# A change to a kernel

A Trainium2 kernel in raw Bass. Each change is traced through the code before it is run; then its result is given, and at the end why.

## The inputs

From the reference program:

~~~python
D_MODEL = 1024
BATCH = 1
SEQ = 512
DEPTH = 2
GRID_W = 64
CTX_LEN = 256
EPS = 1e-6
FOURIER_HEADS = 4
FOURIER_HEAD_DIM = D_MODEL // 8
FOURIER_WIDTH = FOURIER_HEADS * FOURIER_HEAD_DIM
HEAD_DIM = 64
N_Q_HEADS = (D_MODEL // 2) // HEAD_DIM
N_KV_HEADS = 2
GQA_GROUP = N_Q_HEADS // N_KV_HEADS
ATTN_WIDTH = N_Q_HEADS * HEAD_DIM
KV_WIDTH = N_KV_HEADS * HEAD_DIM
Q_END = FOURIER_WIDTH + ATTN_WIDTH
IN_WIDTH = Q_END + 2 * KV_WIDTH
MIX_WIDTH = FOURIER_WIDTH + ATTN_WIDTH
WINDOW = 128
BLOCK = 128
ROPE_THETA = 10000.0
POOL_WINDOWS = (2, 4, 8, 16)
POOL_GROUP = D_MODEL // len(POOL_WINDOWS)
FFN_HIDDEN = ((-(-8 * D_MODEL // 3)) + 255) // 256 * 256
N_EVEN = (DEPTH + 1) // 2
N_ODD = DEPTH // 2
DEPTH_2 = 1
MEM_LEN = 256
NSA_HEADS = 8
NSA_KV_HEADS = 2
NSA_GROUP = NSA_HEADS // NSA_KV_HEADS
SB_HEADS = 8
MIX_WIDTH_2 = (NSA_HEADS + SB_HEADS) * HEAD_DIM
CMP_LEN = 32
CMP_STRIDE = 16
CMP_HIDDEN = 256
SEL_BLOCK = 64
SEL_TOPK = 16
WINDOW_2 = 512
Q_BLOCK = 128
def setup_inputs(seed=0):
    out = dict(first_inputs(seed))
    for name, value in second_inputs(seed + 1).items():
        if name != "x":
            out[name + "_2"] = value
    return out
def setup_inputs(seed=0):
    import zlib
    import numpy as np
    out = dict(_drawn_inputs(seed))
    spreads = {}
    factors = {'ctx': 3.263,
     'norm_mix_g': 3.261,
     'attn_sink': 64.0,
     'nsa_q_norm_2': 8.0,
     'nsa_kc_norm_2': 8.0,
     'nsa_ks_norm_2': 8.0,
     'nsa_kw_norm_2': 8.0,
     'cmp_pos_k_2': 8.0,
     'cmp_pos_v_2': 3.285,
     'mem_x_norm_2': 8.0,
     'mem_kv_norm_2': 8.0,
     'mem_q_norm_2': 8.0,
     'mem_k_norm_2': 8.0,
     'ffn2_norm_2': 3.237}
    for name, (base, spread) in spreads.items():
        noise = np.random.default_rng([zlib.crc32(name.encode()), seed]).standard_normal(out[name].shape)
        drawn = base * np.exp(spread * noise) if base else spread * noise
        out[name] = __import__('jax').numpy.asarray(drawn.astype(out[name].dtype))
    for name, factor in factors.items():
        out[name] = (out[name] * factor).astype(out[name].dtype)
    return out
~~~

## The kernel

This version passes the check below. Parts that the changes do not touch are left out, as marked.

~~~python
from contextlib import ExitStack
import numpy as np
import concourse.bass as bass
from concourse import mybir
ALU = mybir.AluOpType
ACT = mybir.ActivationFunctionType
AXX = mybir.AxisListType.X
F32 = mybir.dt.float32
F32R = mybir.dt.float32r
BF16 = mybir.dt.bfloat16
I32 = mybir.dt.int32
P = 128
T = 512
NC = 8
# ... lines 15 to 17 left out
LC = 256
NCMP = 31
# ... lines 20 to 24 left out
for _n, _w in (("c", 8), ("cc", 8), ("ab0", 48), ("ab1", 48), ("gm0", 8), ("gm1", 8), ("gf0", 8), ("gf1", 8),
               ("pscale", 8), ("fin", 8), ("n1", 8), ("mixg", 8), ("memx", 8), ("memkv", 8), ("n2", 8),
               ("gq", 1), ("gkc", 1), ("gks", 1), ("gkw", 1), ("gmq", 1), ("gmk", 1), ("sink", 8),
               ("pek", 32), ("pev", 32)):
# ... lines 29 to 36 stand in the diff
NB1C = 1664 + 1024
BAND = [0, 388, 780, 1180]
NBAND = 1180 + 416
B2C = {"rot": 0, "tri": 128, "neg1": 256, "sb01": 384}
NB2C = 512
class Signal:
    def __init__(self, sem, table):
        self.sem, self.value, self.table, self.known = sem, 0, table, bool(table)
    def _raise(self, by, keys):
        self.value += by
# ... lines 47 to 49 left out
        return self.sem, by
    def up(self, *keys):
        return self._raise(1, keys)
    def landed(self, *keys):
        return self._raise(16, keys)
# ... lines 55 to 58 left out
        self.kind, self.src, self.tag = kind, src, tag
        self.kc, self.cols = src.shape[1], src.shape[2]
# ... lines 61 to 65 left out
        src = A["ada_w"][layer, k * 256:(k + 1) * 256, j * 1024:(j + 1) * 1024]
# ... lines 67 to 74 left out
    for _ in range(6):
# ... lines 76 to 114 left out
        self.scores, self.masks, self.values = scores, masks, values
# ... lines 116 to 120 left out
def program(nc, A, out, tables):
    ctx = ExitStack()
    with ctx:
        def signal(name):
            return Signal(ctx.enter_context(nc.semaphore(name)), tables.setdefault(name, {}))
        MM, ST, SC, PT, AO = (signal(n) for n in ("pe_product", "pe_statistic", "pe_scores", "pe_turned", "pe_attended"))
        WHI, AX, AE, EX, AF = (signal(n) for n in ("act_weight_hi", "act_split", "act_copied", "act_exp", "act_function"))
        WLO, VX, VE, VS, VA, VF = (signal(n) for n in ("dve_weight_lo", "dve_split", "dve_copied", "dve_softmax",
                                                       "dve_modulation", "dve_result"))
# ... lines 130 to 137 stand in the diff
            return ctx.enter_context(nc.sbuf_tensor(name, shape, dt, side="right"))
        ps = ctx.enter_context(nc.psum_tensor("ps", [P, 8 * 512], F32))
        pb = [ps[:, i * 512:(i + 1) * 512] for i in range(8)]
        xh = sb("xh", [P, NC, T], F32R)
# ... lines 142 to 148 left out
        cst = sbr("cst", [P, NCST])
# ... lines 150 to 156 left out
        tmp = [sbr(f"tmp{i}", [P, 512]) for i in range(4)]
# ... lines 158 to 164 left out
        mh = sb("mh", [P, NC, LC], F32R, first)
        ml = sb("ml", [P, NC, LC], F32R, first)
        part = ExitStack()
# ... lines 168 to 174 left out
        part = ExitStack()
# ... lines 176 to 178 left out
        qT = sb("qT", [P, 4, T], F32, part)
        folded = sb("folded", [P, 4, T], F32, part)
        kT = sb("kT", [P, T], F32, part)
        kTs = sb("kTs", [P, T], F32, part)
        kcT = sb("kcT", [P, LC], F32, part)
        kcTs = sb("kcTs", [P, LC], F32, part)
# ... lines 185 to 190 stand in the diff
        part.close()
        first.close()
        hidden, gained = {}, {}
        for f in (1, 2, 3, 4):
            part = ExitStack()
            if f == 2:
                mixed = sb("mixed", [P, 4, D], F32, part)
                band = sb("band", [P, NBAND], F32, part)
# ... lines 199 to 203 left out
        w2c = acc[:, 0:512].rearrange("p (z c n) -> p z c n", z=2, c=2)
        b2c = acc[:, 512:1024]
        C2S2 = sb("C2S2", [P, 1280], F32, second)
        C2, S2 = C2S2[:, 0:T], C2S2[:, T:2 * T]
        q2 = sb("q2", [P, 4, T], F32, second)
        ksT = sb("ksT", [P, 2, T], F32, second)
        kwT = sb("kwT", [P, 2, T], F32, second)
# ... lines 211 to 219 left out
        part = ExitStack()
        kcr = sb("kcr", [P, 2, T], F32, part)
        kb = sb("kb", [P, 16, 2 * NCMP], F32, part)
        kbh = sb("kbh", [P, 16, 2 * NCMP], F32R, part)
        kbl = sb("kbl", [P, 16, 2 * NCMP], F32R, part)
        rsm = sb("rsm", [P, T], F32, part)
# ... lines 226 to 231 stand in the diff
        pt2 = sb("pt2", [P, 2, 4 * T], F32, part)
        part.close()
        second.close()
        part = ExitStack()
# ... lines 236 to 248 left out
        ident = cst[:, 0:128]
# ... lines 250 to 255 left out
        def b1(name, w=128, o=0):
            return b1c[:, B1C[name] + o:B1C[name] + o + w]
        def b2(name, w=128):
# ... lines 259 to 264 left out
        before = {c: chunks[i - 1] for i, c in enumerate(chunks) if i}
# ... lines 266 to 282 left out
        def dve_units(e, u):
            while at["dve"] <= u:
# ... lines 285 to 291 left out
                elif units[i].kind == "ada":
                    layer, j, k = units[i].tag
                    e.wait_ge(*RAW[i % 2][i])
                    for kk in range(2):
                        w = r[:, kk * 1024:(kk + 1) * 1024]
                        col = sc[:, 2 * k + kk, 0:1]
                        if 2 * k + kk == 0:
# ... lines 299 to 301 left out
                            e.tensor_scalar(acc[:, :], w, col, None, ALU.mult).then_inc(*VA.up((i, kk)))
                        else:
                            e.wait_ge(*VA[(i, 0) if kk else (max(p for p in range(i) if units[p].kind == "ada"), 1)])
                            e.scalar_tensor_tensor(out=acc[:, :], in0=w, scalar=col, in1=acc[:, :], op0=ALU.mult,
                                                   op1=ALU.add).then_inc(*VA.up((i, kk), *([i, ("sum", layer, j, k)] if kk else [])))
# ... lines 307 to 342 left out
        def pe_modulation(e, layer, j, bank=7):
# ... lines 344 to 349 left out
        def dve_modulation(e, layer, j, bank=7):
# ... lines 351 to 370 left out
        def pe_proj(e, bank, u, col, src_h, src_l, stage=None, nk=NC, k0=0, start=True, stop=True, n=T, kw=0):
            hi, lo = halves(u)
            for k in range(nk):
                if stage is not None:
                    split_ready(e, stage, k0 + k)
                m = mm3(e, pb[bank][:, 0:n], hi[:, kw + k, col:col + P], lo[:, kw + k, col:col + P], src_h[:, k0 + k, 0:n],
                        src_l[:, k0 + k, 0:n], start and k == 0, stop and k == nk - 1)
            return m
# ... lines 379 to 397 left out
        def pe_sums(e, key, src, heads, n, at=0):
# ... lines 399 to 403 left out
        def act_root(e, key, i, heads, n, mean, at=0):
# ... lines 405 to 407 left out
            e.activation(hs[0:w, i, 0:nb * heads], pb[7][0:w, at:at + nb * heads], ACT.Sqrt,
                         bias=cst[0:w, CST["eps"]:CST["eps"] + 1], scale=1.0 / mean).then_inc(*AF.up(("root", key)))
        def dve_token_term(e, stage):
            e.wait_ge(*(AF["root", stage] if stage == 3 else ST["sums", stage]))
            e.tensor_scalar(eh, pb[7][:, 0:4], EPS / D, EPS * EPS, ALU.mult, ALU.add).then_inc(*VF.up(("token term", stage)))
        def dve_head_mean(e, key, i, stage):
            e.wait_ge(*ST["sums", key])
            e.wait_ge(*VF["token term", stage])
            e.scalar_tensor_tensor(out=hs[:, i, :].rearrange("p (b h) -> p b h", h=2),
                                   in0=pb[7][:, 8 * i:8 * i + 8].rearrange("p (b h) -> p b h", h=2), scalar=1.0 / 64,
                                   in1=eh.unsqueeze(2).broadcast_to([P, 4, 2]), op0=ALU.mult, op1=ALU.add).then_inc(
# ... lines 419 to 432 left out
        def pe_spread(e, key, i, heads, n, bank, o=0):
# ... lines 434 to 441 left out
        def act_squares(e, key, src, n, ready, tmp_free, ssum_free):
            e.wait_ge(*ready)
# ... lines 444 to 454 left out
        def dve_squares(e, key, n):
            for c in range(1, NC):
# ... lines 457 to 459 left out
                e.tensor_tensor(ssum[:, 0:n], ssum[:, 0:n], tmp[2 + c % 2][:, 0:n], ALU.add).then_inc(*VF.up(("square", key, c)))
# ... lines 461 to 468 left out
        def dve_norm(e, key, src, n, factor, shift, dh, dl, bank):
            def scaled(c):
                if c > 2:
                    e.wait_ge(*VX[key, c - 3])
                e.scalar_tensor_tensor(out=tmp[c % 3][:, 0:n], in0=src[:, c, 0:n], scalar=factor(c), in1=pb[bank][:, 0:n],
                                       op0=ALU.mult, op1=ALU.mult).then_inc(*VF.up(("scaled", key, c)))
# ... lines 475 to 488 left out
        def dve_factors(e, o, g, src, j, key):
            e.scalar_tensor_tensor(out=cf[:, o:o + 8], in0=src[:, j * 8:j * 8 + 8], scalar=1.0, in1=v_(g, 0, 8), op0=ALU.add,
                                   op1=ALU.mult).then_inc(*VF.up(("factors", key)))
        def dve_head_scaled(e, key, src, gain, n, bank=6):
            e.wait_ge(*ST["spread", key])
            e.scalar_tensor_tensor(out=src, in0=src, scalar=gain, in1=pb[bank][:, 0:n], op0=ALU.mult,
                                   op1=ALU.mult).then_inc(*VF.up(("normed", key)))
        def pe_head_spread(e, key, i, n, bank=6):
            e.wait_ge(*VF["inverse", key])
            pe_spread(e, key, i, 2, n, bank)
        def pe_rope(e, key, rot, src, n=T, bank=5):
            e.matmul(pb[bank][:, 0:n], rot, src, start=True, stop=True).then_inc(*ST.up(("rot", key)))
        def dve_rope(e, key, i, src, cos, sin, scale, n=T, bank=5):
            e.wait_ge(*ST["rot", key])
            e.scalar_tensor_tensor(out=tmp[i][:, 0:n], in0=pb[bank][:, 0:n], scalar=scale, in1=sin, op0=ALU.mult,
                                   op1=ALU.mult).then_inc(*VF.up(("rotated", key)))
            e.scalar_tensor_tensor(out=src, in0=src, scalar=scale, in1=cos, op0=ALU.mult, op1=ALU.mult).then_inc(
# ... lines 506 to 511 stand in the diff
            return [(J.k0 + i, J.groups[i]) for i in range(len(J.groups))]
        def turned(J, k):
            return (VE if k % 2 else AE)[J.name, "turn", k]
        def pe_scores(e, J, ready={}):
            masked = [x[0] for x in J.masks]
            for g0 in range(0, J.heads, 2):
                pair = (g0, g0 + 1)
                if g0 in ready:
                    e.wait_ge(*ready[g0])
# ... lines 521 to 537 left out
        def dve_max(e, J):
            for g in range(J.heads):
# ... lines 540 to 543 left out
                else:
                    e.tensor_reduce(m, ps[:, o:o + J.width], AXX, ALU.max).then_inc(*VS.up((J.name, "raw max", J.n, g)))
                    e.wait_ge(*VS[J.name, "raw max", J.n, g])
                    e.tensor_scalar(m, m, J.sink[:, g:g + 1], -1.0, ALU.max, ALU.mult).then_inc(
# ... lines 548 to 559 left out
        def dve_scale(e, J):
            nh = J.heads
            rs, es = sm[:, J.par, 4:4 + nh], sm[:, J.par, 8:8 + nh]
            if J.sink is not None:
                e.wait_ge(*EX[J.name, "sink", J.n, nh - 1])
                e.tensor_tensor(rs, rs, es, ALU.add).then_inc(*VS.up((J.name, "sum", J.n)))
# ... lines 566 to 570 left out
            if J.gate is not None:
                e.tensor_tensor(rs, rs, J.gate, ALU.mult).then_inc(*VS.up((J.name, "gated", J.n)))
                e.wait_ge(*VS[J.name, "gated", J.n])
            if J.valid is not None:
                e.tensor_scalar(rs, rs, J.valid, None, ALU.mult).then_inc(*VS.up((J.name, "valid", J.n)))
                e.wait_ge(*VS[J.name, "valid", J.n])
            eye = ident.unsqueeze(1).broadcast_to([P, nh, P])
            e.tensor_tensor(diagonal(J), eye, rs.unsqueeze(2).broadcast_to([P, nh, P]), ALU.mult).then_inc(
# ... lines 579 to 647 left out
        def act_split_x(e, key, c, gain, dh=xh):
            e.activation(dh[:, c, :], xT[:, c, :], ACT.Identity, scale=gain).then_inc(*AX.up((key, c)))
        def dve_split_x(e, key, c, gain, dh=xh, dl=xl):
# ... lines 651 to 722 left out
        def dve_first(e, j):
            e.wait_ge(*MM["first turned", j])
            for z, dst in ((0, ada[0]), (1, adac)):
                e.tensor_tensor(dst[:, 8 * j:8 * j + 8].rearrange("p (h c) -> p h c", h=2),
                                pb[4 - j][:, 0:16].rearrange("p (c h z) -> p z h c", c=4, h=2)[:, z],
                                v_("ab0", 8 * j, 8).rearrange("p (h c) -> p h c", h=2), ALU.add).then_inc(
                                    *VF.up(("first", j, z)))
        def dve_prologue(e):
# ... lines 731 to 733 left out
            e.wait_ge(*LAND["consts"]["cst"])
# ... lines 735 to 755 left out
        def dve_context(e):
            dve_inverse(e, "ctx", 0, 1, LC)
            e.wait_ge(*LAND["masks"]["masks"])
            e.tensor_copy(bcs[:, :], bst[:, :]).then_inc(*VF.up("masks"))
            e.wait_ge(*VF["factors", "ctx"])
# ... lines 761 to 770 left out
        def pe_first_turned(e, j):
            pick = cst[:, CST["pick"]:CST["pick"] + 4]
# ... lines 773 to 777 left out
        def pe_prologue(e):
            e.wait_ge(*LAND["consts"]["cst"])
            e.wait_ge(*VF["square", "mem", 7])
# ... lines 781 to 783 left out
            e.wait_ge(*VF["inverse", "mem"])
# ... lines 785 to 787 left out
            pe_proj(e, 0, 0, 0, mh, ml, "mem", n=LC).then_inc(*MM.up(("km", 0)))
            pe_proj(e, 1, 0, P, mh, ml, n=LC).then_inc(*MM.up(("km", 1), ("w", 0)))
            e.wait_ge(*WLO[1])
            pe_proj_tok(e, 2, 1, 0, 256, mh, ml, 0).then_inc(*MM.up(("vm", 0)))
# ... lines 792 to 796 left out
            pe_proj_tok(e, 0, 1, 0, 256, mh, ml, 1).then_inc(*MM.up(("vm", 1), ("w", 1)))
# ... lines 798 to 806 left out
            e.wait_ge(*VF["normed", ("km", 0)])
# ... lines 808 to 811 left out
        def pe_context_sums(e):
            e.wait_ge(*VF["square", "ctx", 7])
            pe_sums(e, "ctx", ssum, 1, LC)
        def pe_context_spread(e):
            e.wait_ge(*VF["inverse", "ctx"])
            pe_spread(e, "ctx", 0, 1, LC, 6)
        def pe_mix_in(e):
            for n in range(4):
# ... lines 820 to 824 left out
                for cc in range(2):
                    c = 2 * n + cc
                    if c == 4:
                        pe_context_sums(e)
                    if c == 5:
                        pe_context_spread(e)
# ... lines 831 to 853 stand in the diff
            for n in range(4):
                u = of["in", n]
                if n:
# ... lines 857 to 859 left out
                for cc in range(2):
                    c = 2 * n + cc
                    if c == 5:
                        act_norm(e, "ctx", mh, LC, lambda c: adac[:, c:c + 1])
                    e.wait_ge(*MM["in", c])
                    e.copy(fT[:, c, :] if c < 4 else qT[:, c - 4, :], pb[c % 4]).then_inc(*AE.up(("in", c)))
            for key, dst, src in (("k", kT[:, :], pb[0]), ("kc", kcT[:, :], pb[1][:, 0:LC]),
# ... lines 867 to 869 left out
        def dve_fold(e, n):
# ... lines 871 to 873 left out
            e.tensor_tensor(y[:, :, 0:256], x[:, :, 0:256], x[:, :, 256:512], ALU.subtract).then_inc(*VF.up(("odd quarters", n)))
            e.wait_ge(*VF["odd quarters", n])
            e.tensor_tensor(x[:, :, 0:256], x[:, :, 0:256], x[:, :, 256:512], ALU.add).then_inc(*VF.up(("sums", n)))
# ... lines 877 to 882 stand in the diff
                if n == 2:
                    dve_context(e)
# ... lines 885 to 894 stand in the diff
            e.wait_ge(*AE["in", "kc"])
            e.dma_start(kcTs[0:64], kcT[64:128]).then_inc(*LAND["kcTs"].landed("low"))
            e.dma_start(kcTs[64:128], kcT[0:64]).then_inc(*LAND["kcTs"].landed("kcTs"))
# ... lines 898 to 902 left out
        def pe_values(e, key, src, n, bank):
            for b in range(n // P):
                m = e.transpose(pb[bank][:, b * P:(b + 1) * P], src[:, b * P:(b + 1) * P], ident)
            m.then_inc(*ST.up(("turned", key)))
        def pe_over_dims(e, c):
            if c % 2 == 0:
                e.wait_ge(*VF["folded", c // 2])
            for tb in range(4):
                if c == 0 and tb == 0:
                    e.wait_ge(*VF["rotated", "k"])
# ... lines 913 to 923 left out
        def pe_fourier(e):
# ... lines 925 to 929 left out
            for c in range(4):
                if c < 3:
                    pe_over_dims(e, c + 1)
                if c == 1:
                    e.wait_ge(*AE["in", "kc"])
# ... lines 935 to 937 left out
                if c == 3:
                    e.wait_ge(*LAND["kTs"]["kTs"])
                    e.wait_ge(*LAND["kcTs"]["kcTs"])
# ... lines 941 to 983 left out
        def first_jobs():
            jobs, k = [], 0
            for i in range(4):
                nb = [b for b in (i - 1, i, i + 1) if 0 <= b < 4]
                m = len(nb)
                for j in range(2):
                    for h2 in range(2):
                        def scores(g, i=i, j=j, h2=h2, nb=nb, m=m):
                            h = 4 * j + 2 * h2 + g
                            r = slice((h % 2) * 64, (h % 2) * 64 + 64)
                            kk, kc = (kT, kcT) if h % 2 == j else (kTs, kcTs)
# ... lines 995 to 997 left out
                        masks = [(n * P, P, b_("prev") if b < i else b_("diag")) for n, b in enumerate(nb) if b != i]
# ... lines 999 to 1315 left out
                    e.tensor_tensor(t, pb[2 + cc], t, ALU.mult).then_inc(*VF.up(("up", f, i)))
# ... lines 1317 to 1454 left out
        def pool_squares(e, stage, parts, n=NC - 1):
            for c in range(1, n):
                e.wait_ge(*AF["square", stage, c])
                if c > 1:
                    e.wait_ge(*GP["square", stage, c - 1])
                e.tensor_tensor(ssum[:, :], ssum[:, :], parts[c % 2], ALU.add).then_inc(*GP.up(("square", stage, c)))
        def act_both(e, c):
# ... lines 1462 to 1465 left out
            e.activation(dst, xT[:, c, :], ACT.Square, scale=v_("fin", c)).then_inc(*AF.up(("ss2", c)))
            act_split_x(e, "n3", c, cf[:, c:c + 1])
        def dve_both(e, c):
            if c:
# ... lines 1470 to 1472 left out
                e.tensor_tensor(ss2, ss2, tmp[c % 2][:, :], ALU.add).then_inc(*VF.up(("ss2", c)))
# ... lines 1474 to 1480 left out
        def act_both_root(e):
            h, h2 = hs[:, 2, 0:4], hs[:, 2, 4:8]
            e.wait_ge(*ST["both sums"])
            e.activation(h, pb[7][:, 0:4], ACT.Sqrt, bias=k_("eps"), scale=1.0 / D).then_inc(*AF.up("root first"))
            e.wait_ge(*VF["second mean"])
            e.activation(h2, h2, ACT.Sqrt, bias=k_("eps")).then_inc(*AF.up("root second"))
        def dve_both_inverse(e):
# ... lines 1488 to 1491 left out
            e.scalar_tensor_tensor(out=h2, in0=pb[7][:, 4:8], scalar=1.0 / D, in1=h, op0=ALU.mult, op1=ALU.mult).then_inc(
                *VF.up("second half mean"))
            e.wait_ge(*VF["second half mean"])
            e.tensor_tensor(h2, h2, h, ALU.mult).then_inc(*VF.up("second mean"))
# ... lines 1496 to 1498 left out
            e.tensor_tensor(h2, h2, h, ALU.mult).then_inc(*VF.up("inverse both"))
# ... lines 1500 to 1503 left out
        def dve_both_spread(e):
# ... lines 1505 to 1507 left out
            for c in range(NC):
                e.scalar_tensor_tensor(out=xT[:, c, :], in0=xT[:, c, :], scalar=v_("fin", c), in1=pb[5], op0=ALU.mult,
                                       op1=ALU.mult).then_inc(*VF.up(("final", c)))
            e.wait_ge(*VF["both roots"])
        def pe_head_sums(e, key, sq, at, free, n=T):
            e.wait_ge(*free)
            e.wait_ge(*AF["square", key])
            pe_sums(e, key, tmp[sq], 2, n, at)
        def pe_rope2(e, key, src, n=T, normed=None, bank=5):
            e.wait_ge(*VF["normed", normed or key])
            pe_rope(e, key, b2("rot"), src, n, bank)
# ... lines 1519 to 1534 left out
        def pe_w_in(e):
# ... lines 1536 to 1543 left out
            pe_proj(e, 2, u, 0, xh, xl).then_inc(*MM.up(("in2", "q2")))
            pe_head_sums(e, "q0", 0, 8, VF["token term", 3])
            pe_head_sums(e, "q1", 1, 16, VF["token term", 3])
            pe_proj(e, 3, u, P, xh, xl).then_inc(*MM.up(("in2", "q3"), ("w", u)))
# ... lines 1548 to 1550 left out
            e.wait_ge(*LAND["sel"]["sel"])
            for z, src, bank in ((0, ang, 4), (1, nf, 5)):
                e.wait_ge(*AF["sin", z])
# ... lines 1554 to 1556 left out
            u = of["q2", 2]
            e.wait_ge(*WLO[u])
            e.wait_ge(*AE["raw", "q0"])
            pe_proj(e, 0, u, 0, xh, xl).then_inc(*MM.up(("in2", "kc raw")))
            pe_head_sums(e, "q3", 3, 32, VF["mean", "q2"])
            e.wait_ge(*VF["roots in"])
            pe_head_spread(e, "q0", 1, T, 6)
            e.wait_ge(*AE["angles", 0])
            pe_head_spread(e, "q1", 2, T, 4)
            e.wait_ge(*AE["raw", "q1"])
            pe_proj(e, 1, u, P, xh, xl).then_inc(*MM.up(("in2", "vc raw"), ("w", u)))
            e.wait_ge(*AE["angles", 1])
# ... lines 1569 to 1585 stand in the diff
            pe_values(e, "vs", tmp[1], T, 4)
            pe_head_spread(e, "ks", 1, T, 6)
            u = of["kw"]
# ... lines 1589 to 1595 stand in the diff
            e.wait_ge(*WLO[u])
            pe_proj(e, 2, u, 0, xh, xl).then_inc(*MM.up(("in2", "vw")))
            pe_cmp_turn(e, 0)
            pe_head_spread(e, "kw", 2, T, 6)
            e.wait_ge(*AE["raw", "ks"])
# ... lines 1601 to 1604 left out
            e.wait_ge(*AE["raw", "kw"])
            e.wait_ge(*AE["hid", 0])
            e.wait_ge(*LAND["w2c"]["w2c"])
            for f in range(2):
                m = e.matmul(pb[1][:, 0:2 * NCMP], w2c[:, 0, f, :], hid[:, f, :], start=f == 0, stop=f == 1)
            m.then_inc(*MM.up(("in2", "kc")))
            e.wait_ge(*VE["scaled", "vw"])
# ... lines 1612 to 1619 stand in the diff
                    u = of[name, y]
                    sides = name == "sq" and y == 1
                    if not sides:
                        e.wait_ge(*WLO[u])
                    for cc in range(2):
# ... lines 1625 to 1629 left out
                        elif name == "sq" and c == 1:
                            e.wait_ge(*AE["kc"])
# ... lines 1632 to 1635 left out
                        pe_proj(e, cc, u, cc * P, xh, xl).then_inc(*MM.up(("in2", name, c), *([("w", u)] if cc else [])))
                        if name == "sq" and c == 0:
                            pe_head_sums(e, "kc", 0, 0, VF["mean", "kw"], n)
                        elif name == "sq" and c == 1:
                            for b in range(4):
                                m = e.transpose(pb[2][:, b * 24:(b + 1) * 24], tmp[1][0:24, b * P:(b + 1) * P], cst[0:24, 0:24])
                            m.then_inc(*ST.up(("turned", "gates")))
                            e.wait_ge(*VF["normed", "kw"])
# ... lines 1644 to 1650 stand in the diff
                        pe_cmp(e, 1, 1)
                    elif name == "sq":
                        e.wait_ge(*AE["hid", 1])
                        for j in range(2):
                            for f in range(2):
                                m = e.matmul(pb[6][0:NCMP, j * P:(j + 1) * P], hid[:, f, j * NCMP:(j + 1) * NCMP],
                                             w2c[:, 1, f, :], start=f == 0, stop=f == 1)
# ... lines 1658 to 1678 left out
        def act_hid(e, z):
            e.wait_ge(*ST["turned", "hid", z])
            if z:
                e.wait_ge(*MM["in2", "kc"])
            e.copy(hid[:, :, :], pb[3][:, 0:128].rearrange("p (f n) -> p f n", f=2)[:, :, 0:2 * NCMP]).then_inc(
                *AE.up(("hid", z)))
        def act_w_in(e):
# ... lines 1686 to 1716 left out
            e.wait_ge(*MM["in2", "kc"])
            e.copy(kcC[:, :], pb[1][:, 0:n]).then_inc(*AE.up("kc"))
            e.wait_ge(*AE["kc"])
            e.wait_ge(*ST["turned", "vw"])
            e.activation(tmp[0][:, 0:n], kcC[:, :], ACT.Square).then_inc(*AF.up(("square", "kc")))
# ... lines 1722 to 1734 left out
            for y in range(2):
                act_ahead(e, of["sv", y])
                for tb in range(4):
                    e.wait_ge(*MM["sv", y, tb])
                    e.activation(vsb[:, tb, y * 256:(y + 1) * 256], pb[2 + tb % 3][:, 0:256], ACT.Identity,
                                 scale=rcol[:, tb:tb + 1]).then_inc(*AE.up(("sv", (y, tb))))
        def dve_angles(e):
# ... lines 1742 to 1748 left out
            e.wait_ge(*LAND["pos"]["pos"])
            step(e.tensor_copy(ang, posi))
            last()
            step(e.tensor_scalar(ang, ang, cst[rows33, CST["freq"]:CST["freq"] + 1], None, ALU.mult))
# ... lines 1753 to 1770 left out
        def dve_compressed(e, z, key):
            e.wait_ge(*MM["in2", key])
            e.tensor_tensor(kcr[:, z, :], pb[z], rsm[:, :], ALU.mult).then_inc(*VF.up(("compressed", z)))
# ... lines 1774 to 1790 left out
        def dve_stick_in(e, name, c):
            e.wait_ge(*MM["in2", name, c])
            if name == "sq":
                e.scalar_tensor_tensor(out=qsT[:, c, :], in0=pb[c % 2], scalar=0.125, in1=rsm[:, :], op0=ALU.mult,
                                       op1=ALU.mult).then_inc(*VE.up((name, c)))
            else:
                e.tensor_tensor(ksbT[:, c, :], pb[c % 2], rsm[:, :], ALU.mult).then_inc(*VE.up((name, c)))
        def dve_scaled(e, key, dst, src, factor, free):
# ... lines 1799 to 1804 stand in the diff
            dve_ahead(e, of["q2", 0])
            dve_token_term(e, 3)
            dve_inverse(e, 3, 0, 1, T)
            e.wait_ge(*VF["inverse", 3])
            e.tensor_copy(rcol[:, :], hs[:, 0, 0:4]).then_inc(*VF.up("root columns"))
            dve_ahead(e, of["q2", 1])
            e.wait_ge(*ST["sums", "q1"])
# ... lines 1812 to 1817 left out
            dve_head_mean(e, "q2", 3, 3)
            dve_inverse(e, "q2", 3, 2, T)
            dve_ahead(e, of["q2", 2])
            dve_compressed(e, 0, "kc raw")
            dve_head_mean(e, "q3", 4, 3)
            dve_head_scaled(e, "q0", q2[:, 0, :], gq, T, 6)
            dve_inverse(e, "q3", 4, 2, T)
            dve_head_scaled(e, "q1", q2[:, 1, :], gq, T, 4)
            dve_blocks(e, 0)
            dve_compressed(e, 1, "vc raw")
            dve_blocks_low(e, 0)
# ... lines 1829 to 1839 stand in the diff
            dve_ahead(e, of["cmp", 0, 0])
            dve_head_scaled(e, "ks", ksT[:, 0, :], v_("gks"), T)
# ... lines 1842 to 1848 stand in the diff
            dve_ahead(e, of["vw"])
            dve_scaled(e, "vw", tmp[0][:, :], pb[2], rsm[:, :], ST["sums", "ks"])
# ... lines 1851 to 1857 stand in the diff
            dve_head_scaled(e, "kc", kcC[:, :], v_("gkc"), n)
            dve_stick_in(e, "sq", 1)
            dve_weight_sides(e, of["sq", 1])
            dve_ahead(e, of["sq", 1])
            for j in range(2):
                dve_rope(e, ("kc", j), 2 + j, kcC[:, j * NCMP:(j + 1) * NCMP], C2[:, 31:T:16], S2[:, 31:T:16], 1.0, NCMP, 5 + 2 * j)
# ... lines 1864 to 1871 left out
        def pool_positions(e):
            e.wait_ge(*ST["both sums"])
            for b in range(5):
                n = 8 if b < 4 else 1
                src = A["positions_2"][:, (b % 4) * P:(b % 4 + 1) * P].partition_broadcast(n).rearrange("p a t -> p (a t)")
                e.dma_start(an[8 * b:8 * b + n, 3, :].bitcast(I32), src).then_inc(
                    *LAND["pos"].landed(b, *(["pos"] if b == 4 else [])))
        def pool_w_in(e):
# ... lines 1880 to 1891 stand in the diff
        def nsa_jobs():
            jobs, k = [], 0
            for i in range(4):
                for j in range(2):
                    for br in range(3):
                        def scores(g, i=i, j=j, br=br):
                            h = 4 * j + g
                            r = slice((h % 2) * 64, (h % 2) * 64 + 64)
                            q = q2[r, h // 2, i * P:(i + 1) * P]
# ... lines 1901 to 1904 left out
                        if br:
                            v, masks = v2s if br == 1 else v2w, [(i * P, P, b_("diag"))]
                            values = [(b * P, P, v[:, b, j * P:(j + 1) * P]) for b in range(i + 1)]
                        else:
                            values, masks = [(0, NCMP, vcC[0:NCMP, j * P:(j + 1) * P])], [(0, NCMP, b_("cmp", NCMP, 32 * i))]
# ... lines 1910 to 1963 left out
        def act_stick_logs(e, n):
            e.wait_ge(*EX["abs", n])
            e.activation(ze[n % 2], ze[n % 2], ACT.Exp, scale=-1.0).then_inc(*EX.up(("small", n)))
            e.wait_ge(*EX["small", n])
            e.activation(ze[n % 2], ze[n % 2], ACT.Ln, bias=k_("one")).then_inc(*EX.up(("log", n)))
        def dve_stick_logs(e, n):
# ... lines 1970 to 1977 left out
            e.scalar_tensor_tensor(out=zs[par], in0=stick_scores(n), scalar=0.0, in1=ze[par], op0=ALU.max, op1=ALU.add).then_inc(
# ... lines 1979 to 1983 left out
            if i == 3:
                e.tensor_tensor(u[:, :, P:2 * P], z[:, :, 2 * P:3 * P], z[:, :, 3 * P:4 * P], ALU.add).then_inc(
                    *VS.up(("stick", "later", n)))
                e.wait_ge(*VS["stick", "later", n])
                e.tensor_tensor(u[:, :, 0:P], z[:, :, P:2 * P], u[:, :, P:2 * P], ALU.add).then_inc(*VS.up(*last))
            else:
                e.tensor_tensor(u[:, :, 0:P], z[:, :, 2 * P:3 * P], z[:, :, 3 * P:4 * P], ALU.add).then_inc(*VS.up(*last))
# ... lines 1991 to 2234 left out
        def _(e):
            sp_prologue(e)
            ov = out.rearrange("(c p) t -> p c t", p=P)
            for c in range(NC):
                e.wait_ge(*VF[4, "residual", c])
                e.dma_start(ov[:, c, :], xT[:, c, :]).then_inc(*LAND["out"].landed(c))
            e.wait_ge(*LAND["out"][NC - 1])
        @block.gpsimd
        def _(e):
# ... lines 2244 to 2252 left out
        def _(e):
# ... lines 2254 to 2283 left out
        def _(e):
# ... lines 2285 to 2300 left out
            e.tensor_tensor(cf[:, 0:8], v_("fin", 0, 8), v_("n1", 0, 8), ALU.mult).then_inc(*VF.up("first gains"))
# ... lines 2302 to 2309 left out
        def _(e):
# ... lines 2311 to 2326 left out
    for _ in range(n - 1):
# ... lines 2328 to 2334 left out
def constants():
    f = np.float32
    r = np.arange(P)
    cst = np.zeros((P, NCST), f)
    cst[:, 0:128] = np.eye(P)
    cst[:, 128:256] = 1
    cst[:, 256:384] = (r[:, None] // 64) == (r[None] // 64)
    cst[:, CST["eps"]] = EPS
    cst[:, CST["one"]] = 1
    cst[:, CST["half"]] = 0.5
    freq = (np.float64(500000.0) ** (-np.arange(0, 16, 2, dtype=np.float32).astype(np.float64) / 16)).astype(f)
    d = r % 64
# ... lines 2347 to 2352 stand in the diff
    masks[:, BCS["diag"]:][:, :128] = np.where(k <= q, 0, NEG)
    masks[:, BCS["prev"]:][:, :128] = np.where(k >= q, 0, NEG)
    masks[:, BCS["sbm"]:][:, :128] = np.where(q < k, 0, NEG)
    for i in range(4):
        ends = np.arange(NCMP) * 16 + 31
        masks[:, BCS["cmp"] + 32 * i:][:, :NCMP] = np.where(ends[None] <= q + i * P, 0, NEG)
    b1 = np.zeros((P, NB1C), f)
    rot = np.zeros((P, P), f)
    rot[r[1::2], r[0::2]] = -1
    rot[r[0::2], r[1::2]] = 1
    b1[:, 0:128] = rot
# ... lines 2364 to 2377 left out
    b2 = np.zeros((P, NB2C + 512), f)
    rot = np.zeros((P, P), f)
# ... lines 2380 to 2390 left out
    band = []
# ... lines 2392 to 2395 left out
    band = np.concatenate(band, 1).astype(f)
# ... lines 2397 to 2429 left out
    for _ in range(2):
# ... lines 2431 to 2437 left out
~~~

## The check

Each version is built for the chip and then run in the instruction-level simulator with its race detector on. The run must end, and the outputs must be finite and agree with the reference within bounds. A version can fail by a data race, a semaphore race, a deadlock, NaN or inf, wrong values, a read of memory that it has not written, or a refusal by the build. The simulator fills memory that was never written with NaN and refuses most reads of bytes that still belong to an earlier tile. The race detector takes semaphore waits and drains, with what follows from them, as order. Queue order serves between TensorE's matmuls and transposes, except in the row-tile case below; on another engine it does not order a compute instruction's write after an earlier compute instruction's read, whatever the distance. It also counts as data races, when nothing orders them, two engines on one PSUM bank and 32-partition quadrant, reads included; two matmuls from different row tiles of one tiling mode into one bank and quadrant; and two Pool instructions in which different Q7 cores both read or both write the same 16 partitions, the cores being counted from each operand's start partition. A wait on an engine's compute instruction covers its earlier compute instructions. Most reads of SBUF or PSUM bytes last written under another tensor's name are refused, padding included.

## Change 1, to the kernel above

~~~diff
--- before.py
+++ after.py
@@ -29,8 +29,8 @@
     VEC[_n] = (_at, _w)
     _at += _w
 NVEC = _at
-CST = {"ident": 0, "ones": 128, "bd": 256, "eps": 384, "one": 385, "freq": 386, "valid": 387, "zero": 388, "half": 389, "pick": 390}
-NCST = 394
+CST = {"ident": 0, "ones": 128, "bd": 256, "eps": 384, "one": 385, "freq": 386, "valid": 387, "zero": 388, "half": 389, "pick": 390, "sign1": 394, "sign2": 396}
+NCST = 398
 BCS = {"ident": 0, "diag": 128, "prev": 256, "sbm": 384, "cmp": 512}
 NBCS = 512 + 4 * 32
 B1C = {"rot": 0, "cos": 128, "sin": 640, "cd": 1152, "cn": 1664, "sn": 1664 + 512}
@@ -130,8 +130,9 @@
         GP = signal("pool_result")
         RAW = [signal("landed_raw0"), signal("landed_raw1")]
         FB = [signal(f"landed_first{n}") for n in range(8)]
-        LAND = {n: signal("landed_" + n) for n in ("consts", "mem", "x", "ctx", "masks", "b1", "kTs", "kcTs", "band", "b2", "w2c",
+        LAND = {n: signal("landed_" + n) for n in ("consts", "mem", "x", "ctx", "masks", "b1", "kTs", "kcTs", "pairs0", "pairs1", "band", "b2", "w2c",
                                                    "sel", "pos", "ksT", "kwT", "out")}
+        PAIRS = [signal(f"landed_second_pairs{n}") for n in range(4)]
         def sb(name, shape, dt=F32, stack=ctx):
             return stack.enter_context(nc.sbuf_tensor(name, shape, dt))
         def sbr(name, shape, dt=F32):
@@ -185,6 +186,7 @@
         vt = sb("vt", [P, 4, 256], F32, part)
         vct = sb("vct", [P, 2, 256], F32, part)
         pr = sb("pr", [P, 2, 2, 640], F32, part)
+        pairs = sb("pairs", [P, 2, T], F32, part)
         pt = fab[:, 0:2560].rearrange("p (a b) -> p a b", a=2)
         ab = [fab[:, 2048:3072].rearrange("p (c t) -> p c t", c=4),
               pr[:, :, :, :].rearrange("p a b c -> p (a b c)")[:, 0:1024].rearrange("p (t c) -> p t c", t=4)]
@@ -226,6 +228,7 @@
         rcol = sb("rcol", [P, 4], F32, part)
         sel = sb("sel", [P, T], F32, part)
         hidt = sb("hidt", [P, 256], F32, part)
+        pairs2 = sb("pairs2", [P, 4, T], F32, part)
         part.close()
         part = ExitStack()
         pr2 = sb("pr2", [P, 2, 4, T], F32, part)
@@ -506,6 +509,15 @@
                 *VF.up(("rope a", key)))
             e.wait_ge(*VF["rope a", key])
             e.tensor_tensor(src, src, tmp[i][:, 0:n], ALU.add).then_inc(*VF.up(("rope", key)))
+        def dve_rope_landed(e, key, i, src, other, landed, cos, sin, scale, name):
+            c = CST[name] + (0 if scale == 0.125 else 1)
+            e.wait_ge(*landed)
+            e.scalar_tensor_tensor(out=tmp[i][:, :], in0=other, scalar=cst[:, c:c + 1], in1=sin, op0=ALU.mult,
+                                   op1=ALU.mult).then_inc(*VF.up(("rotated", key)))
+            e.scalar_tensor_tensor(out=src, in0=src, scalar=scale, in1=cos, op0=ALU.mult, op1=ALU.mult).then_inc(
+                *VF.up(("rope a", key)))
+            e.wait_ge(*VF["rope a", key])
+            e.tensor_tensor(src, src, tmp[i][:, :], ALU.add).then_inc(*VF.up(("rope", key)))
         pts = {"first": pt, "nsa": pt2, "mem": pt3}
         prs = {"first": pr, "nsa": pr2, "mem": pr3}
         def score_groups(J):
@@ -831,23 +843,12 @@
                     if c > 3:
                         e.wait_ge(*AE["in", c - 4])
                     pe_proj(e, c % 4, u, cc * P, xh, xl).then_inc(*MM.up(("in", c), *([("w", u)] if cc else [])))
-                    if c > 4:
-                        e.wait_ge(*AE["in", c - 1])
-                        if c == 5:
-                            e.wait_ge(*LAND["b1"]["b1"])
-                        else:
-                            e.wait_ge(*VF["rotated", ("q", c - 6)])
-                        pe_rope(e, ("q", c - 5), b1("rot"), qT[:, c - 5, :])
             u = of["in", 4]
             e.wait_ge(*WLO[u])
             pe_proj(e, 0, u, 0, xh, xl).then_inc(*MM.up(("in", "k")))
+            e.wait_ge(*AE["in", 5])
+            pe_proj(e, 1, u, 0, mh, ml, "ctx", n=LC).then_inc(*MM.up(("in", "kc")))
             e.wait_ge(*AE["in", 7])
-            e.wait_ge(*VF["rotated", ("q", 2)])
-            pe_rope(e, ("q", 3), b1("rot"), qT[:, 3, :])
-            pe_proj(e, 1, u, 0, mh, ml, "ctx", n=LC).then_inc(*MM.up(("in", "kc")))
-            e.wait_ge(*AE["in", "k"])
-            e.wait_ge(*VF["rotated", ("q", 3)])
-            pe_rope(e, "k", b1("rot"), kT[:, :])
             pe_proj(e, 3, u, P, xh, xl).then_inc(*MM.up(("in", "v")))
             pe_proj(e, 4, u, P, mh, ml, n=LC).then_inc(*MM.up(("in", "vc"), ("w", u)))
         def act_mix_in(e):
@@ -877,6 +878,21 @@
             e.wait_ge(*VF["sums", n])
             e.tensor_tensor(y[:, :, 256:384], x[:, :, 0:128], x[:, :, 128:256], ALU.add).then_inc(*VF.up(("quarter 0", n)))
             e.tensor_tensor(y[:, :, 384:512], x[:, :, 0:128], x[:, :, 128:256], ALU.subtract).then_inc(*VF.up(("folded", n)))
+        def first_rope(c):
+            return (("q", c), qT[:, c, :], AE["in", 4 + c]) if c < 4 else ("k", kT[:, :], AE["in", "k"])
+        def pool_first_pairs(e, c):
+            key, src, ready = first_rope(c)
+            e.wait_ge(*ready)
+            if c > 1:
+                e.wait_ge(*VF["rotated", first_rope(c - 2)[0]])
+            e.dma_start(pairs[0:P:2, c % 2, :], src[1:P:2]).then_inc(*LAND[f"pairs{c % 2}"].landed((c, "even")))
+            e.dma_start(pairs[1:P:2, c % 2, :], src[0:P:2]).then_inc(*LAND[f"pairs{c % 2}"].landed(c))
+        def dve_first_rope(e, c):
+            key, src, ready = first_rope(c)
+            if c == 0:
+                e.wait_ge(*LAND["b1"]["b1"])
+            dve_rope_landed(e, key, 2 + c % 2, src, pairs[:, c % 2, :], LAND[f"pairs{c % 2}"][c], b1("cos", T), b1("sin", T),
+                            0.125 if c < 4 else 1.0, "sign1")
         def dve_mix_in(e):
             for n in range(1, 4):
                 dve_ahead(e, of["in", n])
@@ -885,10 +901,12 @@
                 if n > 1:
                     dve_fold(e, n - 2)
                     for c in ((0,) if n == 2 else (1, 2)):
-                        dve_rope(e, ("q", c), 2 + c % 2, qT[:, c, :], b1("cos", T), b1("sin", T), 0.125)
-            dve_rope(e, ("q", 3), 3, qT[:, 3, :], b1("cos", T), b1("sin", T), 0.125)
-            dve_rope(e, "k", 2, kT[:, :], b1("cos", T), b1("sin", T), 1.0)
+                        dve_first_rope(e, c)
+            dve_first_rope(e, 3)
+            dve_first_rope(e, 4)
         def pool_mix_in(e):
+            for c in range(5):
+                pool_first_pairs(e, c)
             e.wait_ge(*VF["rope", "k"])
             e.dma_start(kTs[0:64], kT[64:128]).then_inc(*LAND["kTs"].landed("low"))
             e.dma_start(kTs[64:128], kT[0:64]).then_inc(*LAND["kTs"].landed("kTs"))
@@ -1569,17 +1587,13 @@
             pe_head_spread(e, "q2", 3, T, 5)
             e.wait_ge(*AE["raw", "q2"])
             pe_head_spread(e, "q3", 4, T, 2)
-            e.wait_ge(*LAND["b2"]["b2"])
-            pe_rope2(e, "q0", q2[:, 0, :], bank=6)
-            pe_rope2(e, "q1", q2[:, 1, :], bank=4)
             u = of["ks"]
             e.wait_ge(*WLO[u])
             e.wait_ge(*VF["compressed", 0])
             pe_proj(e, 0, u, 0, xh, xl).then_inc(*MM.up(("in2", "ks")))
-            pe_rope2(e, "q2", q2[:, 2, :], bank=5)
-            pe_rope2(e, "q3", q2[:, 3, :], bank=7)
+            e.wait_ge(*VF["normed", "q3"])
             pe_proj(e, 2, u, P, xh, xl).then_inc(*MM.up(("in2", "vs"), ("w", u)))
-            pe_head_sums(e, "ks", 0, 8, VF["rotated", "q3"])
+            pe_head_sums(e, "ks", 0, 8, VF["normed", "q3"])
             e.wait_ge(*AE["raw", "q3"])
             pe_cmp(e, 0, 0)
             e.wait_ge(*VE["scaled", "vs"])
@@ -1589,7 +1603,6 @@
             e.wait_ge(*WLO[u])
             e.wait_ge(*VF["compressed", 1])
             pe_proj(e, 1, u, 0, xh, xl).then_inc(*MM.up(("in2", "kw"), ("w", u)))
-            pe_rope2(e, "ks", ksT[:, 0, :])
             pe_cmp(e, 0, 1)
             pe_head_sums(e, "kw", 1, 16, VF["mean", "ks"])
             u = of["vw"]
@@ -1612,8 +1625,6 @@
             e.wait_ge(*AE["values", "vs"])
             pe_values(e, "vw", tmp[0], T, 4)
             pe_cmp(e, 1, 0)
-            e.wait_ge(*VF["rotated", "ks"])
-            pe_rope2(e, "kw", kwT[:, 0, :])
             n = 2 * NCMP
             for s, name in enumerate(("sq", "sk")):
                 for y in range(2):
@@ -1644,7 +1655,6 @@
                             pe_head_spread(e, "kc", 3, n)
                         elif name == "sq" and c == 2:
                             pe_cmp_turn(e, 1)
-                            e.wait_ge(*VF["rotated", "kw"])
                             for j in range(2):
                                 pe_rope2(e, ("kc", j), kcC[:, j * NCMP:(j + 1) * NCMP], NCMP, "kc", 5 + 2 * j)
                     if name == "sq" and y == 0:
@@ -1799,6 +1809,21 @@
             e.wait_ge(*MM["in2", key])
             e.wait_ge(*free)
             e.tensor_tensor(dst, src, factor, ALU.mult).then_inc(*VE.up(("scaled", key)))
+        second_rope = {"q0": (q2[:, 0, :], 0, 2), "q1": (q2[:, 1, :], 1, 3), "q2": (q2[:, 2, :], 2, 2), "q3": (q2[:, 3, :], 3, 3),
+                       "ks": (ksT[:, 0, :], 0, 2), "kw": (kwT[:, 0, :], 1, 3)}
+        def pool_second_pairs(e, key):
+            src, slot, _ = second_rope[key]
+            e.wait_ge(*VF["normed", key])
+            if key[0] == "k":
+                e.wait_ge(*VF["rotated", f"q{slot}"])
+            for o in (0, 64):
+                for to, by in ((o, o + 8), (o + 8, o)):
+                    e.dma_start(pairs2[to:to + 8, slot, :], src[by:by + 8]).then_inc(
+                        *PAIRS[slot].landed((key, to), *([key] if to == 72 else [])))
+        def dve_second_rope(e, key):
+            src, slot, i = second_rope[key]
+            dve_rope_landed(e, key, i, src, pairs2[:, slot, :], PAIRS[slot][key], C2, S2, 0.125 if key[0] == "q" else 1.0,
+                            "sign2")
         def dve_w_in(e):
             n = 2 * NCMP
             gq = v_("gq")
@@ -1829,11 +1854,11 @@
             dve_head_scaled(e, "q2", q2[:, 2, :], gq, T, 5)
             dve_head_scaled(e, "q3", q2[:, 3, :], gq, T, 2)
             e.wait_ge(*AE["angles", 1])
-            dve_rope(e, "q0", 2, q2[:, 0, :], C2, S2, 0.125, bank=6)
+            dve_second_rope(e, "q0")
             dve_ahead(e, of["ks"])
-            dve_rope(e, "q1", 3, q2[:, 1, :], C2, S2, 0.125, bank=4)
-            dve_rope(e, "q2", 2, q2[:, 2, :], C2, S2, 0.125, bank=5)
-            dve_rope(e, "q3", 3, q2[:, 3, :], C2, S2, 0.125, bank=7)
+            dve_second_rope(e, "q1")
+            dve_second_rope(e, "q2")
+            dve_second_rope(e, "q3")
             dve_scaled(e, "vs", tmp[1][:, :], pb[2], rsm[:, :], ST["sums", "q1"])
             dve_head_mean(e, "ks", 1, 3)
             dve_inverse(e, "ks", 1, 2, T)
@@ -1842,7 +1867,7 @@
             dve_ahead(e, of["kw"])
             dve_blocks(e, 1)
             dve_ahead(e, of["cmp", 0, 1])
-            dve_rope(e, "ks", 2, ksT[:, 0, :], C2, S2, 1.0)
+            dve_second_rope(e, "ks")
             dve_head_mean(e, "kw", 2, 3)
             dve_inverse(e, "kw", 2, 2, T)
             dve_blocks_low(e, 1)
@@ -1851,7 +1876,7 @@
             dve_head_scaled(e, "kw", kwT[:, 0, :], v_("gkw"), T)
             dve_scaled(e, "gates", tmp[1][0:24, :], pb[0][0:24, :], rsm[0:24, :], ST["sums", "kw"])
             dve_ahead(e, of["cmp", 1, 0])
-            dve_rope(e, "kw", 3, kwT[:, 0, :], C2, S2, 1.0)
+            dve_second_rope(e, "kw")
             dve_ahead(e, of["sq", 0])
             dve_inverse(e, "kc", 3, 2, n)
             dve_stick_in(e, "sq", 0)
@@ -1880,12 +1905,17 @@
             e.wait_ge(*MM[3, "out", 7])
             e.dma_start(sel[:, :], A["b2c"][:, NB2C:NB2C + T]).then_inc(*LAND["sel"].landed("sel"))
             e.dma_start(b2c, A["b2c"][:, 0:NB2C]).then_inc(*LAND["b2"].landed("b2"))
+            e.memset(pairs2[:, :, :], 0.0).then_inc(*GP.up("no pairs"))
+            e.wait_ge(*GP["no pairs"])
+            for c in range(4):
+                pool_second_pairs(e, f"q{c}")
             e.wait_ge(*ST["angles", 1])
             for z, name in ((0, "cmp_w2_k_2"), (1, "cmp_w2_v_2")):
                 for y in range(2):
                     e.dma_start(w2c[:, z, :, y * 64:(y + 1) * 64], A[name][0].rearrange("(c p) n -> p c n", p=P)).then_inc(
                         *LAND["w2c"].landed((z, y), *(["w2c"] if z and y else [])))
             for key, dst in (("ks", ksT), ("kw", kwT)):
+                pool_second_pairs(e, key)
                 e.wait_ge(*VF["rope", key])
                 e.dma_start(dst[0:64, 1, :], dst[64:128, 0, :]).then_inc(*LAND[key + "T"].landed("low"))
                 e.dma_start(dst[64:128, 1, :], dst[0:64, 0, :]).then_inc(*LAND[key + "T"].landed(key + "T"))
@@ -2347,6 +2377,10 @@
     cst[:32, CST["freq"]] = np.tile(freq, 4)
     cst[:, CST["valid"]] = r >= 31
     cst[:, CST["pick"]:CST["pick"] + 4] = (r[:, None] % 64) == (np.array([0, 1, 32, 33])[None])
+    pairs = np.where(r % 2 == 0, -1, 1)[:, None]
+    halves_ = np.where(r % 64 < 8, -1, 1)[:, None]
+    cst[:, CST["sign1"]:CST["sign1"] + 2] = pairs * np.array([[0.125, 1.0]])
+    cst[:, CST["sign2"]:CST["sign2"] + 2] = halves_ * np.array([[0.125, 1.0]])
     masks = np.zeros((P, NBCS), f)
     q, k = r[:, None], r[None]
     masks[:, 0:128] = np.eye(P)
~~~

### Trace

1. The diff, hunk by hunk.
- `CST` gains `sign1` at 394 and `sign2` at 396; `NCST` becomes 398.
- New signals: `pairs0`, `pairs1`, and four `PAIRS`.
- New SBUF tensors: `pairs` [128,2,512] and `pairs2` [128,4,512], 4096 and 8192 bytes a partition.
- New `dve_rope_landed`: reads a DMA-filled swapped copy, writes `tmp[i]` and `src`.
- `pe_mix_in` loses five `pe_rope` calls (bank 5) and their waits; `kc` now waits `AE["in", 5]`.
- New `pool_first_pairs` and `dve_first_rope`, with five trips on Pool and DVE.
- `pe_w_in` loses the rotations of q0 to q3, ks and kw, along with `e.wait_ge(*LAND["b2"]["b2"])` and two `rotated` waits.
- New `pool_second_pairs` and `dve_second_rope`; `pool_w_in` gains a memset of `pairs2`.
- `constants()` fills the four sign columns.

2. Constants. The old matrix is `rot[r[1::2], r[0::2]] = -1`, `rot[r[0::2], r[1::2]] = 1`, so even rows of `rot.T @ src` hold minus the next row and odd rows plus the previous one. `pairs[0:P:2] <- src[1:P:2]` with sign -1 on even rows gives the same. Column 394 carries 0.125 and column 395 carries 1.0, and `c = CST[name] + (0 if scale == 0.125 else 1)` picks them. For the second rotation, rows 0-7 and 8-15 of each 64 swap and the rest are zeroed. The builder lines of the second `rot` are left out; the printed part shows no mismatch.

3. First pairs, by hand. c=0: Pool waits `AE["in", 4]`, and two DMAs raise `pairs0` to 16 and 32; DVE waits 32, which needs every part of both. c=1 does the same on `pairs1`. c=2 first waits `VF["rotated", ("q", 0)]`, so slot 0 has been read, then reaches 64. c=4 waits `rotated` of q2 and reaches 96 on `pairs0`. The in-place write of `src` comes after the landing wait, hence after the DMA's read. These orders stand.

4. Does `tmp[2]` at c=2 get written while the final add of q0 still reads it? DVE queue order does not serve. The q1 trip in between executes `e.wait_ge(*VF["rope a", key])`, and that instruction follows q0's last add; a wait on a compute instruction covers the earlier compute instructions of its engine. The same line protects c=3 and c=4. For c=0, `dve_fold(e, 0)` precedes it, with its wait on `("odd quarters", 0)` covering the context norm's reads on DVE.

5. PSUM in `pe_mix_in`. Chunk 4 sits in bank 0, and `k` writes bank 0. The removed `AE["in", c - 1]` at c=5 gave `AE["in", 4]`; the loop now waits only up to `AE["in", 3]`, and `AE["in", 5]` comes after `k`. Is bank 0 open? Before `k`, PE waits `WLO[u]` of unit `in 4`. DVE makes low halves in `dve_ahead`, printed for n = 1 to 3. If unit `in 4` is made at n=3, DVE has already passed `dve_first_rope(e, 0)`, whose landing depends on `AE["in", 4]`. The depth of `dve_ahead` is left out, so this is plausible but not settled. `kc` in bank 1 waits `AE["in", 5]`, `v` in bank 3 waits `AE["in", 7]`: both match chunk mod 4. Afterwards `pe_over_dims` waits `VF["rotated", "k"]`, implying `AE["in", "k"]`.

6. Deadlock of the first part? q0 needs `AE["in", 4]`, which needs MM of chunk 4 and no later DVE work. ACT's context norm at c=5 needs `dve_context`, which DVE issues before the q0 rotation. k needs `WLO` of `in 4`, issued before the q1 trip or earlier. No cycle appears.

7. Second pairs. Is `pairs2` written on every row before DVE reads it? `e.memset(pairs2[:, :, :], 0.0)` covers all rows, Pool waits `GP["no pairs"]`, then each key issues four DMAs with `to` = 0, 8, 64, 72; the key itself is on 72, value 64. ks on slot 0 reaches 128 after waiting `rotated` of q0. SBUF memset is legal on GpSimd. The memset also follows `MM[3, "out", 7]`, as the neighbouring `sel` load does.

8. Pool order. q0 to q3 wait for `normed`, which does not need the later `w2c` load; ks is issued before `VF["rope", "ks"]` is awaited, and kw likewise. No cycle. `tmp[2]` and `tmp[3]` are protected by the intervening `rope a` waits as in step 4. PE bank 2 for `vs` gets `VF["normed", "q3"]`, which covers DVE's earlier reads of banks 6, 4 and 5 too.

9. What leaves with the removed block in `pe_w_in`? The line `e.wait_ge(*LAND["b2"]["b2"])`. Does anything on PE still read `b2c`? Yes: `pe_rope2(e, ("kc", j), kcC[...], NCMP, "kc", 5 + 2 * j)` remains. Its body is `e.wait_ge(*VF["normed", normed or key])` then `pe_rope(e, key, b2("rot"), src, n, bank)`, and `pe_rope` is a bare matmul. Both have only that one wait.

10. Who writes those bytes? Pool's `e.dma_start(b2c, ...).then_inc(*LAND["b2"].landed("b2"))`. Can another chain bring this landing to PE? `VF["normed", "kc"]` comes from DVE's chain on sums, root and spread, and the gain is in the vector table; none of the printed links waits `LAND["b2"]`. `LAND["sel"]` and `LAND["w2c"]` are other semaphores of other DMAs. The Trainium skill, on DMA, says that two DMAs through the same engine are not ordered in their writes and that only the full completion semaphore shows that data landed. So a later `w2c` landing proves nothing about `b2`, nor does Pool's own passage to later instructions.

11. Could an unprinted line wait for `b2`? Several lines of `pe_w_in` and `dve_w_in` are left out, but the removed wait stood ahead of every printed use of `b2` on PE, and no second one is printed. Timing makes stale data unlikely, since the load starts long before, but the race detector asks for order and not for luck.

12. Space: 4 KiB and 8 KiB are added in stacked regions; no total can be formed from the printed lines.

13. Weighing: the unordered read of `b2("rot")` against the `b2` load exists on every schedule by the printed lines. The bank 0 reuse is a weaker doubt of the same kind. The space is unknown. The forecast is a data race on `b2c` at the compressed-key rotation.

Verdict before the run: it fails with a data race (chance of passing: 12 in 100).

### Result

The version passed the check. It also gave the right result on a Trainium2 chip.

## Why change 1 passed

A near version failed with a semaphore race:

~~~text
SemaphoreRace: DVE (I-3130) waits for semaphore $135 landed_pairs >= 32, which can be met by Pool (I-509) (incremented it to 16), Pool (I-510) (incremented it to 32) and also by Pool (I-512) (incremented it to 48), Pool (I-513) (incremented it to 64): on hardware the wait may pass after either.
~~~

From that version to this one (the hunks that bear on the fault; 2 others are left out):

~~~diff
--- before.py
+++ after.py
@@ -131,6 +131,7 @@
         RAW = [signal("landed_raw0"), signal("landed_raw1")]
         FB = [signal(f"landed_first{n}") for n in range(8)]
-        LAND = {n: signal("landed_" + n) for n in ("consts", "mem", "x", "ctx", "masks", "b1", "kTs", "kcTs", "pairs", "pairs2", "band", "b2", "w2c",
+        LAND = {n: signal("landed_" + n) for n in ("consts", "mem", "x", "ctx", "masks", "b1", "kTs", "kcTs", "pairs0", "pairs1", "band", "b2", "w2c",
                                                    "sel", "pos", "ksT", "kwT", "out")}
+        PAIRS = [signal(f"landed_second_pairs{n}") for n in range(4)]
         def sb(name, shape, dt=F32, stack=ctx):
             return stack.enter_context(nc.sbuf_tensor(name, shape, dt))
@@ -885,11 +886,11 @@
             if c > 1:
                 e.wait_ge(*VF["rotated", first_rope(c - 2)[0]])
-            e.dma_start(pairs[0:P:2, c % 2, :], src[1:P:2]).then_inc(*LAND["pairs"].landed((c, "even")))
-            e.dma_start(pairs[1:P:2, c % 2, :], src[0:P:2]).then_inc(*LAND["pairs"].landed(c))
+            e.dma_start(pairs[0:P:2, c % 2, :], src[1:P:2]).then_inc(*LAND[f"pairs{c % 2}"].landed((c, "even")))
+            e.dma_start(pairs[1:P:2, c % 2, :], src[0:P:2]).then_inc(*LAND[f"pairs{c % 2}"].landed(c))
         def dve_first_rope(e, c):
             key, src, ready = first_rope(c)
             if c == 0:
                 e.wait_ge(*LAND["b1"]["b1"])
-            dve_rope_landed(e, key, 2 + c % 2, src, pairs[:, c % 2, :], LAND["pairs"][c], b1("cos", T), b1("sin", T),
+            dve_rope_landed(e, key, 2 + c % 2, src, pairs[:, c % 2, :], LAND[f"pairs{c % 2}"][c], b1("cos", T), b1("sin", T),
                             0.125 if c < 4 else 1.0, "sign1")
         def dve_mix_in(e):
@@ -1819,8 +1820,8 @@
                 for to, by in ((o, o + 8), (o + 8, o)):
                     e.dma_start(pairs2[to:to + 8, slot, :], src[by:by + 8]).then_inc(
-                        *LAND["pairs2"].landed((key, to), *([key] if to == 72 else [])))
+                        *PAIRS[slot].landed((key, to), *([key] if to == 72 else [])))
         def dve_second_rope(e, key):
             src, slot, i = second_rope[key]
-            dve_rope_landed(e, key, i, src, pairs2[:, slot, :], LAND["pairs2"][key], C2, S2, 0.125 if key[0] == "q" else 1.0,
+            dve_rope_landed(e, key, i, src, pairs2[:, slot, :], PAIRS[slot][key], C2, S2, 0.125 if key[0] == "q" else 1.0,
                             "sign2")
         def dve_w_in(e):
~~~

The weak place is how a landing count is met. In the near version every trip raised one signal, `LAND["pairs"]`. DVE's wait for 32, meant for the first two DMAs (I-509, I-510), could also be met with increments of I-512 and I-513. By the code these are likely trip c=1's pair, which waits neither for anything DVE did in trip 0 nor for the landing of the first pair.

Here `LAND[f"pairs{c % 2}"]` gives each slot its own signal. `pairs0` takes 16 and 32 at c=0. Trip c=2 reaches it only after `e.wait_ge(*VF["rotated", first_rope(c - 2)[0]])`, hence after DVE's wait for 32; it then reaches 64, and c=4 reaches 96. `PAIRS[slot]` does the same: 64 needs all four DMAs, and ks and kw wait for `VF["rotated", f"q{slot}"]` first.

The deciding rule is in the message: a wait must not be one that two different sets of increments, with nothing to order them, can meet; the Trainium skill on DMA advises one semaphore per in-flight slot, since early completions of a later DMA can fill an earlier count.

The removed `b2` wait is likely covered by PE's `e.wait_ge(*LAND["w2c"]["w2c"])`: those Pool DMAs follow `b2`. The same page says that all 16 engines post for a software-generated DMA, each after its earlier writes.

The trace in hindsight. Step 10 went wrong: "a later `w2c` landing proves nothing about `b2`". It took the skill's warning about dependent DMAs and missed its account of completion. A Pool-issued DMA's full count comes from all 16 engines, each increment landing after that engine's earlier writes. The printed order on Pool is `b2`, then the `pairs2` DMAs of q0 to q3, then `w2c`. PE waits for `w2c` before `pe_rope2(e, ("kc", j), ...)`, and DVE waits for the `PAIRS` landings before `VF["normed", "kc"]`. Either chain would have shown an order; which one, if either, the detector used is not shown. Step 13, which called the read unordered on every schedule, falls with it, and so does step 11's remark that only luck stands behind the read; its remark that no second wait for `b2` is printed is true.

Step 3 counted 32, 64 and 96 correctly, said that 32 needs every part of both DMAs and quoted the `rotated` wait, but used that wait only for slot reuse and did not say that it, with one signal per slot, is what keeps later increments from meeting the wait. Step 5's doubt about bank 0 is no fault in this version: the run raised no bank conflict.

To carry over. When DMAs fill rotating slots, check that no later slot's DMA can raise the awaited semaphore unless it is ordered after that wait or after the increments that the wait counts; and before calling a removed landing wait fatal, check whether the reader waits for a later DMA from the same Pool queue.
